# A change to a kernel

A Trainium2 kernel in raw Bass. Each change is traced through the code before it is run; then its result is given, and at the end why.

## The inputs

From the reference program:

~~~python
D_MODEL = 1024
BATCH = 1
SEQ = 256
DEPTH = 1
HEAD_DIM = 64
MOBA_HEADS = 4
MOBA_BLOCK = 256
MOBA_TOPK = 3
MOBA_Q_CHUNK = 32
FOX_HEADS = 4
ATTN_Q_BLOCK = 128
CONV_CH = 256
CONV_K = 31
MLA_HEADS = 4
MLA_Q_LORA = 256
MLA_KV_LORA = 128
MLA_NOPE = 64
MLA_ROPE = 32
MLA_V = 64
ROPE_THETA = 10000.0
BRANCH_W = 256
N_BRANCH = 4
N_GROUPS = 4
EXPERTS_PER_GROUP = 8
N_EXPERTS = N_GROUPS * EXPERTS_PER_GROUP
TOPK_IN_GROUP = 2
EXPERT_FF = 256
MOE_ROW_BLOCK = 128
NORM_EPS = 1e-6
NEG_INF = -1e30
MOBA_W = MOBA_HEADS * HEAD_DIM
FOX_W = FOX_HEADS * HEAD_DIM
IN_COLS = 3 * MOBA_W + 3 * FOX_W + FOX_HEADS + 2 * CONV_CH + MLA_Q_LORA + MLA_KV_LORA + MLA_ROPE
kernel_name = "hybrid_moba_fox_conv_mla_hmoe"
_drawn_inputs = setup_inputs
def setup_inputs(seed: int = 0) -> dict:
    key = jax.random.key(seed)
    ks = jax.random.split(key, 26)
    f32 = jnp.float32
    nrm = lambda k, shape, sc: jax.random.normal(k, shape, f32) * sc
    L = DEPTH
    return {
        "x": nrm(ks[0], (BATCH, SEQ, D_MODEL), 1.0),
        "norm1_g": 1.0 + nrm(ks[1], (L, D_MODEL), 0.02),
        "w_in": nrm(ks[2], (L, D_MODEL, IN_COLS), D_MODEL ** -0.5),
        "b_forget": 4.0 + nrm(ks[3], (L, FOX_HEADS), 0.5),
        "conv_w": nrm(ks[4], (L, CONV_K, CONV_CH), CONV_K ** -0.5),
        "conv_b": nrm(ks[5], (L, CONV_CH), 0.02),
        "conv_ln_g": 1.0 + nrm(ks[6], (L, CONV_CH), 0.02),
        "conv_ln_b": nrm(ks[7], (L, CONV_CH), 0.02),
        "mla_gq": 1.0 + nrm(ks[8], (L, MLA_Q_LORA), 0.02),
        "mla_wuq": nrm(ks[9], (L, MLA_Q_LORA, MLA_HEADS * (MLA_NOPE + MLA_ROPE)), MLA_Q_LORA ** -0.5),
        "mla_gkv": 1.0 + nrm(ks[10], (L, MLA_KV_LORA), 0.02),
        "mla_wukv": nrm(ks[11], (L, MLA_KV_LORA, MLA_HEADS * (MLA_NOPE + MLA_V)), MLA_KV_LORA ** -0.5),
        "w_gate": nrm(ks[12], (L, N_BRANCH, D_MODEL, D_MODEL), D_MODEL ** -0.5),
        "b_gate": nrm(ks[13], (L, N_BRANCH, D_MODEL), 0.02),
        "w_branch": nrm(ks[14], (L, N_BRANCH, BRANCH_W, D_MODEL), BRANCH_W ** -0.5),
        "w_out": nrm(ks[15], (L, D_MODEL, D_MODEL), D_MODEL ** -0.5),
        "norm2_g": 1.0 + nrm(ks[16], (L, D_MODEL), 0.02),
        "w_router_group": nrm(ks[17], (L, D_MODEL, N_GROUPS), D_MODEL ** -0.5),
        "b_router_group": nrm(ks[18], (L, N_GROUPS), 0.01),
        "w_router_expert": nrm(ks[19], (L, D_MODEL, N_EXPERTS), D_MODEL ** -0.5),
        "b_router_expert": nrm(ks[20], (L, N_EXPERTS), 0.01),
        "w_exp_gate": nrm(ks[21], (L, N_EXPERTS, D_MODEL, EXPERT_FF), D_MODEL ** -0.5),
        "w_exp_up": nrm(ks[22], (L, N_EXPERTS, D_MODEL, EXPERT_FF), D_MODEL ** -0.5),
        "w_exp_down": nrm(ks[23], (L, N_EXPERTS, EXPERT_FF, D_MODEL), EXPERT_FF ** -0.5),
        "final_g": 1.0 + nrm(ks[24], (D_MODEL,), 0.02),
    }
def setup_inputs(seed=0):
    import zlib
    import numpy as np
    out = dict(_drawn_inputs(seed))
    spreads = {}
    factors = {'conv_ln_b': 15.98,
     'mla_gq': 3.167,
     'mla_gkv': 4.641,
     'b_gate': 3.142,
     'b_router_group': 14.304,
     'b_router_expert': 27.202,
     'final_g': 23.252,
     'b_forget': 24.696,
     'conv_b': 5.073,
     'conv_ln_g': 8.0,
     'norm2_g': 4.47}
    for name, (base, spread) in spreads.items():
        noise = np.random.default_rng([zlib.crc32(name.encode()), seed]).standard_normal(out[name].shape)
        drawn = base * np.exp(spread * noise) if base else spread * noise
        out[name] = __import__('jax').numpy.asarray(drawn.astype(out[name].dtype))
    for name, factor in factors.items():
        out[name] = (out[name] * factor).astype(out[name].dtype)
    return out
~~~

## The kernel

This version passes the check below. Parts that the changes do not touch are left out, as marked.

~~~python
from contextlib import ExitStack
import numpy as np
import concourse.bass as bass
from concourse import mybir
F32 = mybir.dt.float32
F32R = mybir.dt.float32r
I32 = mybir.dt.int32
ALU = mybir.AluOpType
ACT = mybir.ActivationFunctionType
AXX = mybir.AxisListType.X
P = 128
D = 1024
T = 256
TT = T // P
KD = D // P
# ... lines 16 to 29 left out
STEP_FROM = (0, 4, 16, 8, 12, 24)
STEPS = len(STEP_FROM)
GROUPS = 2 * STEPS
# ... lines 33 to 45 left out
PARTW = 4 * 260
NPART = 4
# ... lines 48 to 69 left out
for _n, _c in (("ident", P), ("tri", 256), ("iota", STEP_SLOTS), ("down", EG),
# ... lines 71 to 75 left out
def shape_tables():
# ... lines 77 to 95 left out
    put("down", np.arange(EG) - 100)
    return t
def after(engine, semaphore, value):
    if not isinstance(value, int) or value > 0:
        engine.wait_ge(semaphore, value)
def trunk_kernel(nc, A, out):
    ctx = ExitStack()
    with ctx:
# ... lines 104 to 108 left out
        def alias(name, of, at, n, dt):
            return nc.alloc_sbuf_tensor_at(name, [P, n], dt, offset=placed[of] + 4 * at)[:, :]
        names = """params_in ident_in tables_in norm_in wmla_in bias_in router_in
# ... lines 112 to 121 left out
            rank_ps total_ps counts_sb sel_ready gather_ps xe_ready key_ready columns_ps places_ready rows_ps order_ready over_ready
            wselt_ps selt_sb hid_ps gate_ps hid_t hid_ready hidt_ps hidt_sb y_ps y_hi y_split o_ps
# ... lines 124 to 135 left out
        def area(at, n):
            return EX[:, mixer_area + at:mixer_area + at + n]
# ... lines 138 to 157 left out
        def carver(area_ap, size):
            used = [0]
            def carve(n, start=None):
                if start is not None:
# ... lines 162 to 215 left out
        HTTV = mo(512)
        HTT = HTTV.rearrange("p (a j c) -> p a j c", a=2, j=2)
# ... lines 218 to 281 left out
        HGB = vv(32)
        kept = carver(PAR[:, 2:NROWS], NROWS - 2)
        POS, KEPT_OG, KEPT_OE1, KEPT_OE2 = kept(NE), kept(TT * NG), kept(TT * EG), kept(TT * EG)
        CNT = HGB
        UNITS_OF = BR[:, 0:1 + MAX_UNITS]
        gap = (EXTRA_AT - MISC_AT) // 2
        LIST = alias("expert_list", "w_parts", MISC_AT, gap, I32)
        dd = carver(alias("destinations", "w_parts", MISC_AT + gap, gap, F32), gap)
        WGT = dd(4).rearrange("p (c t) -> p c t", c=2)
        DEST = dd(4).rearrange("p (c t) -> p c t", c=2)
        OVER = dd(4).rearrange("p (c t) -> p c t", c=2)
        AT = dd(4 * STEPS).rearrange("p (n c t) -> p n c t", c=2, t=TT)
        def rope_row(head):
            return 64 * (head % 2) + 32 * (head // 2)
        def par(name, i=0):
            c = ROWS[name] + i
            return PAR[:, c:c + 1]
        bank = [ctx.enter_context(nc.psum_tensor(f"bank{i}", [P, 512], F32)) for i in range(8)]
        PA, PB, BRB, S0, S1, PT, PV, MISC = bank
        OUT = (S0, S1, PT, PV)
        HT = (PA, PB, BRB, MISC)
# ... lines 303 to 309 stand in the diff
        out_v = out[0].rearrange("(t p) d -> p t d", p=P)
        w_in_v = A["w_in"][0].rearrange("(p k) n -> p k n", k=KD)
        w_out_v = A["w_out"][0].rearrange("(m p) n -> p m n", p=P)
        e_gate = A["w_exp_gate"][0].rearrange("e (p k) f -> e p (k f)", k=KD)
        e_up = A["w_exp_up"][0].rearrange("e (p k) f -> e p (k f)", k=KD)
        e_down = A["w_exp_down"][0].rearrange("e (p j) d -> e p (j d)", j=2)
        def unit_dma(n):
            raw = RAW[n % NRAW]
            if n < NIN:
                _, a, b = W_IN_UNITS[n]
                return raw[:, 0:8 * (b - a)].rearrange("p (k n) -> p k n", k=8), w_in_v[:, :, a:b]
            if n < NIN + NGATE:
                g = n - NIN
                i, u = BRANCHES[g // 4], g % 4
                cols = slice(u * 256, u * 256 + 256)
                return (raw[:, 0:2048].rearrange("p (k n) -> p k n", k=8),
                        A["w_gate"][0, i].rearrange("(p k) n -> p k n", k=8)[:, :, cols])
            u = n - NIN - NGATE
            return raw[:, 0:2048].rearrange("p (m n) -> p m n", m=2), w_out_v[:, 2 * u:2 * u + 2, :]
        def branch_dma(g):
            i, u = BRANCHES[g // 4], g % 4
# ... lines 331 to 334 left out
        def part(w, q, cols=slice(0, 1024)):
            at = (q % NPART) * PARTW
            return w[:, at + cols.start:at + cols.stop]
# ... lines 338 to 353 left out
        def part_slice(w, q, where):
            a, b, k = where
            if k is None:
                return part(w, q, slice(a, b))
            return part(w, q).rearrange("p (k n) -> p k n", k=k)[:, :, a:b]
        def tiles(n, pair):
            at = STEP_FROM[n]
            if at < WIDE:
                return [(at + 2 * pair + e, CAP_WIDE * e, CAP_WIDE) for e in range(2)]
            return [(at + 4 * pair + e, CAP_NARROW * e, CAP_NARROW) for e in range(4)]
        LOADS = []
        for g in range(GROUPS):
            for position, _, _ in tiles(g // 2, g % 2):
                LOADS += [(position, 0, g), (position, 1, g)]
            if g not in (0, GROUPS - 2):
                for early in range(g - 1 if g in (1, GROUPS - 1) else g, g + 1):
                    LOADS += [(position, 2, early) for position, _, _ in tiles(early // 2, early % 2)]
        LOAD_OF = {(position, kind): i for i, (position, kind, _) in enumerate(LOADS)}
        FIRST_SORTED = min(i for i, (position, _, _) in enumerate(LOADS) if position >= STATIC)
        LAST = len(LOADS)
        HALVED = range(LAST - 4, LAST)
        def given_back(i):
            _, kind, g = LOADS[i - RING]
            return (min(LOAD_OF[position, 0] for position, _, _ in tiles(g // 2, g % 2)), kind) if kind < 2 else (i - RING, kind)
        ISSUE = sorted(range(RING, LAST), key=given_back)
        def landed(i):
            return 16 * (i // RING + 1)
        def ring_loads(r):
            return len(range(r, len(LOADS), RING))
        def wide(pair, k):
# ... lines 384 to 391 stand in the diff
        ranks_read = {}
        block = ctx.enter_context(nc.Block())
        def f32(ap):
            return ap.bitcast(F32)
        def stripes(ap):
            return ap.rearrange("p (q k) -> p k q", k=KD)
        def by_k(ap):
            return ap.rearrange("p (k q) -> p k q", k=KD)
        @block.sync
        def _(sp):
            for t in range(TT):
                sp.dma_start(H[:, t, :], x_v[:, t, :]).then_inc(x_tile_in[t], 16)
            def load_unit(n):
                if n >= NRAW:
                    sp.wait_ge(s.w_lo, 2 * (n - NRAW) + 2)
                dst, src = unit_dma(n)
                if n:
                    sp.dma_start(dst, src).then_inc(raw_in[n % NRAW], 16)
                else:
                    sp.dma_start(dst[:, :, 0:P], src[:, :, 0:P]).then_inc(s.first_half, 16)
                    sp.dma_start(dst[:, :, P:2 * P], src[:, :, P:2 * P]).then_inc(raw_in[n % NRAW], 16)
# ... lines 413 to 475 left out
            def freed(i):
# ... lines 477 to 479 left out
                elif kind == 1:
# ... lines 481 to 551 left out
        def _(act):
# ... lines 553 to 565 left out
            def split_hi(q):
# ... lines 567 to 574 left out
                for where, raw in part_copies(q):
                    ins = nc.scalar.activation(part_slice(WH, q, where), raw, ACT.Copy)
# ... lines 577 to 579 left out
            for b in range(4):
                act.wait_ge(s.xt_ps, b + 1)
                for k in (2 * b, 2 * b + 1):
                    nc.scalar.activation(XH[:, k * T:(k + 1) * T], bank[4 + b][:, (k % 2) * T:(k % 2 + 1) * T], ACT.Copy,
# ... lines 584 to 596 left out
            def attend(p):
                b, hp = PAIRS[p]
                for h in range(2):
# ... lines 600 to 602 left out
                    nc.scalar.activation((PTS, PTS2)[h], (PT, MISC)[h][:, 0:384], ACT.Copy).then_inc(s.pt_sb, 1)
                act.wait_ge(s.pv_ps, 2 * p + 2)
                nc.scalar.activation(YT[b][:, hp, :], PV[:, 0:T], ACT.Copy).then_inc(s.attn_ready, 1)
            def projection(n):
# ... lines 607 to 610 left out
                if kind.endswith("q"):
                    nc.scalar.activation(flat(Q[b]), pb[:, :], ACT.Copy).then_inc(s.proj_evac, 1)
                else:
                    act.wait_ge(s.zeros_ready, 2)
                    for h in range(HEADS):
                        r = slice(64 * (h % 2), 64 * (h % 2) + 64)
                        ins = nc.scalar.activation(KB[b][r, h, :], pb[r, (h // 2) * T:(h // 2 + 1) * T], ACT.Copy)
                    ins.then_inc(s.proj_evac, 1)
            def merged_hi(m):
                act.wait_ge(s.merged, NGATE - 8 + m // 2 + 1)
                for i in (m, m + 1):
                    nc.scalar.activation(MH[:, i * T:(i + 1) * T], M[:, i * T:(i + 1) * T], ACT.Copy, scale=0.5)\
                        .then_inc(s.merge_hi, 1)
            def branch_x_hi(i):
# ... lines 625 to 633 left out
                nc.scalar.activation(BXH, YT[b], ACT.Copy).then_inc(s.branch_x_hi, 1)
            def branch_w_hi(g):
# ... lines 636 to 640 left out
                nc.scalar.activation(BWH[g % 2], BRAW[g % NRAW].rearrange("p (j n) -> p j n", j=2), ACT.Copy)\
                    .then_inc(s.branch_w_hi, 1)
            split_hi(1)
            for n in range(NIN + NGATE + 1):
# ... lines 645 to 657 left out
                if n == 1:
                    act.wait_ge(s.part_done, 2)
                    nc.scalar.activation(flat(CQ), PA[:, :], ACT.Copy)
                    nc.scalar.activation(TMPA, PA[:, :], ACT.Square).then_inc(s.cq_step, 1)
                if n == 2:
                    act.wait_ge(s.part_done, 4)
                    nc.scalar.activation(CKV, PB[:, 0:T], ACT.Copy)
# ... lines 665 to 676 left out
                if n == 6:
                    act.wait_ge(s.part_done, 12)
                    act.wait_ge(s.kpe_ps, 1)
                    nc.scalar.activation(TMPB, PB[:, :], ACT.Copy).then_inc(s.conv_a_sb, 1)
# ... lines 681 to 684 left out
                if n == 10:
                    act.wait_ge(s.part_done, 20)
                    nc.scalar.activation(VM[:, 0, :], PB[:, 0:T], ACT.Copy)
                    nc.scalar.activation(VM[:, 1, :], MISC[:, 0:T], ACT.Copy).then_inc(s.proj_evac, 1)
# ... lines 689 to 713 left out
            for t in range(TT):
# ... lines 715 to 720 left out
                def residual_hi():
                    act.wait_ge(s.h_rstd, t + 1)
                    nc.scalar.activation(by_k(XH[:, t * D:(t + 1) * D]), stripes(H[:, t, :]), ACT.Copy, scale=RS[:, t:t + 1])\
                        .then_inc(s.hs_hi, 1)
                residual_root()
                residual_hi()
                if t == 0:
                    for quarter in range(3):
                        act.wait_ge(s.hst_ps, quarter + 1)
                        nc.scalar.activation(M[:, quarter * 512:(quarter + 1) * 512], HT[quarter][:, :], ACT.Copy).then_inc(s.hst_sb_act, 1)
            act.wait_ge(s.total_ps, 1)
            nc.scalar.activation(CNT, S0[:, 0:NE], ACT.Copy).then_inc(s.counts_sb, 1)
            act.wait_ge(s.router_exp, 1)
            nc.scalar.activation(RB[:, 8:16], RB[:, 0:8], ACT.Exp).then_inc(s.router_exp, 1)
            act.wait_ge(s.router_exp, 3)
            nc.scalar.activation(RB[:, 18:20], RB[:, 16:18], ACT.Exp).then_inc(s.router_exp, 1)
            def tanh_gate(n, pair):
                after(act, s.hid_ps, n * 2 + pair + 1)
                if not (isinstance(n, int) and n == 0):
                    after(act, s.hid_ready, n * 2 + pair)
                nc.scalar.activation(TH[:, pair, :], hidden_bank(n, pair)[:, 0:FF], ACT.Tanh, scale=0.5).then_inc(s.hid_t, 1)
# ... lines 742 to 748 stand in the diff
                for k in (2 * b, 2 * b + 1):
                    nc.scalar.activation(M[:, k * T:(k + 1) * T], src[:, (k % 2) * T:(k % 2 + 1) * T], ACT.Copy,
                                         scale=G2[:, k:k + 1]).then_inc(s.xe_ready, 1)
            def step(n, gathering=False):
                tanh_gate(n, 0)
                y_high(n, 0, 0)
# ... lines 755 to 776 stand in the diff
                take_gathered(0, b, bank[b])
            first_step()
            for n in range(1, STEPS - 1):
                step(n, True)
            count = act.value_load(LIST[0:1, NE:NE + 1], min_val=0, max_val=MAX_OVER)
            n = STEPS - 1
            tanh_gate(n, 0)
            act.wait_ge(s.final_g_ps, 1)
            for half in range(2):
                nc.scalar.activation(FG[:, half * 512:half * 512 + 512], (STEP_Y, SPARE)[half][:, :], ACT.Copy)\
                    .then_inc(s.final_g_ready, 1)
            tanh_gate(n, 1)
            act.wait_ge(s.warm, 2)
            warm_roots()
            y_high(n, 0, 0)
            y_high(n, 0, 1)
            act.wait_ge(s.y_ps, n * 4 + 3)
            nc.scalar.activation(LAST_Y[:, 0, :], HIDDEN[:, :], ACT.Copy, scale=WS[:, 1:2]).then_inc(s.y_hi, 1)
            def square(t, half, total):
                return nc.scalar.activation(SQUARES[2 * half + t], ACC[2 * t + half][:, :], ACT.Square, accum_out=total[:, t:t + 1])
            act.wait_ge(s.half_added, 1)
            square(0, 0, SS).then_inc(s.final_sq, 1)
            act.wait_ge(s.y_ps, n * 4 + 4)
            nc.scalar.activation(LAST_Y2[:, 0:T], STEP_Y[:, 0:T], ACT.Copy, scale=WS[:, 1:2]).then_inc(s.y_hi, 1)
            act.wait_ge(s.half_added, 2)
            square(1, 0, SS).then_inc(s.final_sq, 1)
            with act.If(count > 0):
                with act.Fori(0, count) as j:
                    for b in range(4):
                        take_gathered(j + STEPS, b, gather_bank(STEPS, b))
                    step(j + STEPS)
                act.wait_ge(s.o_ps, count * 4 + 2 * GROUPS)
# ... lines 809 to 817 left out
            for t in range(TT):
                act.wait_ge(s.o_ps, count * 4 + (2 * GROUPS - 1 + t))
# ... lines 820 to 823 left out
            for t in range(TT):
                act.wait_ge(s.final_rstd, t + 1)
                nc.scalar.activation(YOUT[:, t, 0:512], YOUT[:, t, 0:512], ACT.Copy, scale=RS[:, t:t + 1]).then_inc(s.first_half_out, 1)
        @block.vector
        def _(dve):
# ... lines 829 to 865 left out
            def logits(p):
# ... lines 867 to 873 left out
                for h in range(2):
# ... lines 875 to 880 left out
                    elif b == 1:
# ... lines 882 to 924 left out
            for n in range(NIN + NGATE + 1):
# ... lines 926 to 976 left out
                if n == 5:
                    dve.wait_ge(s.kpe_ps, 1)
                    for h in range(HEADS):
                        at = rope_row(h)
                        ins = V.tensor_copy(KPE[at:at + 32, h, :], S1[at:at + 32, 0:T])
# ... lines 982 to 985 left out
                    for h in range(HEADS):
                        at = 64 * (h % 2)
                        r = slice(at, at + HEADS)
                        ins = V.tensor_scalar(CB[r, h, :], MISC[r, T:2 * T], TABS[r, at + h:at + h + 1], -8.0, ALU.mult, ALU.mult)
# ... lines 990 to 1079 left out
            def below(n):
                return tab("down")[:, 0:n]
# ... lines 1082 to 1153 left out
            def order_places():
                dve.wait_ge(s.columns_ps, 1)
                olink(V.tensor_copy(COLS[some, :], STEP_Y[some, 64:66]))
# ... lines 1157 to 1162 left out
            def order_rows():
                dve.wait_ge(s.places_ready, 2)
                dve.wait_ge(s.rows_ps, 1)
                olink(V.tensor_copy(POS, STEP_Y[:, 128:128 + NE]))
                V.tensor_copy(LIST[0:1, 0:NE], STEP_Y[0:1, 96:96 + NE]).then_inc(s.order_ready, 1)
# ... lines 1168 to 1227 left out
                for t in range(TT):
                    V.tensor_tensor(WSEL[:, t, :].rearrange("p (e c) -> p e c", e=QUAD),
                                    f32(SEL[:, t, :]).rearrange("p (e c) -> p e c", e=QUAD),
                                    WT[:, t, n * QUAD:(n + 1) * QUAD].unsqueeze(2).to_broadcast([P, QUAD, CAP_WIDE]), ALU.mult)\
                        .then_inc(s.wsel_ready, 1)
            def place(n, part, place):
                after(dve, s.wselt_ps, n * 2)
                after(dve, s.gather_ps, n * 4)
                slot = tab("iota")[:, 0:STEP_SLOTS]
                for t in range(TT):
                    V.tensor_scalar(SEL[:, t, :], slot, place(0, t), None, ALU.is_equal).then_inc(s.sel_part, 1)
                    V.tensor_scalar(WSEL[:, t, :], slot, place(0, t), WGT[:, 0, t:t + 1], ALU.is_equal, ALU.mult)\
                        .then_inc(s.wsel_part, 1)
                    if t:
                        after(dve, s.wsel_ready, n * 2 + 1)
                    V.tensor_scalar(WSEL2, slot, place(1, t), WGT[:, 1, t:t + 1], ALU.is_equal, ALU.mult).then_inc(s.wsel_part, 1)
                    after(dve, s.sel_part, part * 2 + t + 1)
                    V.scalar_tensor_tensor(SEL[:, t, :], slot, place(1, t), f32(SEL[:, t, :]), ALU.is_equal, ALU.add)\
                        .then_inc(s.sel_chain, 1)
                    after(dve, s.wsel_part, part * 4 + 2 * t + 2)
# ... lines 1248 to 1254 stand in the diff
                after(dve, s.hid_t, n * 2 + pair + 1)
                V.scalar_tensor_tensor(TH[:, pair, :], TH[:, pair, :], 1.0, hidden_bank(n, pair)[:, 0:FF], ALU.add, ALU.mult)\
                    .then_inc(s.step_chain, 1)
                after(dve, s.step_chain, n * 2 + pair + 1)
                V.scalar_tensor_tensor(TH[:, pair, :], TH[:, pair, :], 0.5, hidden_bank(n, pair)[:, FF:2 * FF], ALU.mult, ALU.mult)\
                    .then_inc(s.hid_ready, 1)
            def hidden_t(n, pair):
                after(dve, s.hidt_ps, n * 2 + pair + 1)
                V.tensor_copy(HTT[:, pair, :, :], turned_bank(n, pair)[:, 0:T].rearrange("p (j c) -> p j c", j=2))\
                    .then_inc(s.hidt_sb, 1)
            def slot_weights(n, pair):
                after(dve, s.wselt_ps, n * 2 + pair + 1)
                V.reduce_max(WS[:, pair:pair + 1], TURNED[:, 0:T], AXX).then_inc(s.slot_weight, 1)
                after(dve, s.slot_weight, n * 2 + pair + 1)
                V.tensor_scalar(SELT[:, pair, :], TURNED[:, 0:T], 0.0, None, ALU.is_gt).then_inc(s.selt_sb, 1)
            def step(n, select_next=None):
                hidden(n, 0)
                hidden_t(n, 0)
                slot_weights(n, 1)
                y_low(n, 0, 0)
                y_low(n, 0, 1)
                if select_next is not None:
# ... lines 1277 to 1283 stand in the diff
            def select_sorted(n):
                olink(V.tensor_scalar(AT[:, n], DEST, -1.0 * STEP_SLOTS * n, None, ALU.add))
                place(n, n - 2, lambda c, t: AT[:, n, c, t:t + 1])
            for t in range(TT):
                token_ranks(t)
                quad(0, t)
            for half in range(2):
                residual_lo(1, half)
            dve.wait_ge(s.counts_sb, 1)
            order_keys()
            differences()
            router_weights()
            weigh_quad(0)
            order_places()
            for t in range(TT):
                quad(1, t)
            order_rows()
            hidden(0, 0)
            hidden_t(0, 0)
            slot_weights(0, 0)
            hidden(0, 1)
            slot_weights(0, 1)
            y_low(0, 0, 0)
            hidden_t(0, 1)
# ... lines 1308 to 1315 stand in the diff
                step(n, lambda: select_sorted(n + 1))
                if n == LIST_AFTER:
                    overflow_list(n)
            dve.wait_ge(s.over_ready, 1)
            count = dve.value_load(LIST[0:1, NE:NE + 1], min_val=0, max_val=MAX_OVER)
            n = STEPS - 1
            hidden(n, 0)
            hidden_t(n, 0)
            V.tensor_tensor(DIAGONAL.rearrange("p (q k) -> p q k", k=KD), ident.unsqueeze(2).to_broadcast([P, P, KD]),
                            FG_COLS.unsqueeze(1).to_broadcast([P, P, KD]), ALU.mult).then_inc(s.diagonal_ready, 1)
            slot_weights(n, 1)
            hidden(n, 1)
            hidden_t(n, 1)
            y_low(n, 0, 0)
            y_low(n, 0, 1)
            dve.wait_ge(s.y_hi, n * 4 + 3)
            V.scalar_tensor_tensor(LAST_Y[:, 1, :], HIDDEN[:, :], WS[:, 1:2], f32(LAST_Y[:, 0, :]), ALU.mult, ALU.subtract)\
                .then_inc(s.y_split, 1)
            def first_half(t):
                return V.tensor_tensor(YOUT[:, t, 0:512], ACC[2 * t][:, :], FG[:, 0:512], ALU.mult)
            dve.wait_ge(s.final_g_ready, 2)
# ... lines 1337 to 1339 left out
            V.tensor_scalar(LAST_Y2[:, T:2 * T], SPARE[:, 0:T], WS[:, 1:2], None, ALU.mult).then_inc(s.y_split, 1)
            dve.wait_ge(s.final_sq, 2)
            link(first_half(1))
            with dve.If(count > 0):
                with dve.Fori(0, count) as j:
                    place(j + STEPS, j + (STEPS - 2), lambda c, t: OVER[:, c, t:t + 1])
                    after(dve, s.sel_chain, j * 2 + (2 * STEPS + 2))
                    after(dve, s.wsel_ready, j * 2 + (2 * STEPS + 2))
                    V.tensor_scalar(OVER, OVER, -1.0 * STEP_SLOTS, None, ALU.add).then_inc(s.over_moved, 1)
                    after(dve, s.over_moved, j + 1)
                    slot_weights(j + STEPS, 0)
                    step(j + STEPS)
# ... lines 1352 to 1363 left out
        def _(pe):
# ... lines 1365 to 1477 left out
            for n in range(NIN + NGATE):
# ... lines 1479 to 1546 left out
                elif n == 9:
# ... lines 1548 to 1550 left out
                else:
# ... lines 1552 to 1554 left out
                    elif n == 4:
                        pe.wait_ge(s.fox_f, 1)
                    elif n == 5:
                        pe.wait_ge(s.proj_evac, 1)
                    elif n == 6:
                        pe.wait_ge(s.proj_evac, 2)
                    elif n == 7:
                        pe.wait_ge(s.conv_a_sb, 1)
                    elif n == 8:
                        pe.wait_ge(s.conv_t, 1)
                    elif n == NIN:
                        pe.wait_ge(s.proj_evac, 4)
                    elif n == NIN + 1:
                        pe.wait_ge(s.proj_evac, 5)
                    elif n > NIN + 1:
# ... lines 1570 to 1618 left out
            for t in range(TT):
                for k in range(KD):
# ... lines 1621 to 1623 left out
                    at = 64 * (k % 2)
                    ins = mm(S0[at:at + 64, t * P:(t + 1) * P], WRP[:, k, :], M[:, (t * KD + k) * P:(t * KD + k + 1) * P],
# ... lines 1626 to 1628 left out
            for t in range(TT):
                ins = mm(S0[:, TT * P + t * 36:TT * P + (t + 1) * 36], HALF_LOGITS[:, t * P:(t + 1) * P], BOTH_HALVES,
                         start=True, stop=True)
            ins.then_inc(s.logits_ps, 1)
            def keep_awake(b, count, columns=512):
                for _ in range(count):
                    mm(bank[b][:, 0:columns], M[:, 0:P], M[:, 0:columns], start=True, stop=True)
            for i, (t, half) in enumerate(OUT_ORDER):
                ins = mm(ACC[i][:, :], ident, H[:, t, half * 512:half * 512 + 512], start=True, stop=True)
            ins.then_inc(s.acc_ready, 1)
            pe.wait_ge(s.sel_ready, 1)
            o32 = RB[:, RB_O32:RB_O32 + TT * NE].rearrange("p (t e) -> p t e", t=TT)
            mm(PB[:, 0:NE], tri0, o32[:, 0, :], start=True, stop=True).then_inc(s.rank_ps, 1)
            mm(BRB[:, 0:NE], ones_mat, o32[:, 0, :], start=True, stop=False)
            mm(BRB[:, 0:NE], tri0, o32[:, 1, :], start=False, stop=True).then_inc(s.rank_ps, 1)
            mm(S0[:, 0:NE], ones_mat, o32[:, 0, :], start=True, stop=False)
            mm(S0[:, 0:NE], ones_mat, o32[:, 1, :], start=False, stop=True).then_inc(s.total_ps, 1)
            keep_awake(0, 1, T)
            xe = M[:, :].rearrange("p (k c) -> p k c", k=KD)
            xh4 = XH[:, :].rearrange("p (t k q) -> p t k q", t=TT, k=KD)
            xl4 = XL[:, :].rearrange("p (t k q) -> p t k q", t=TT, k=KD)
# ... lines 1650 to 1659 stand in the diff
                        sel = SEL[:, t, :]
                        mm(dst, xh4[:, t, k, :], sel, start=(t == 0), stop=False)
                        ins = mm(dst, xl4[:, t, k, :], sel, start=False, stop=(t == TT - 1))
                ins.then_inc(s.gather_ps, 1)
            def select_t(n, pair):
                if pair == 0:
                    after(pe, s.wsel_ready, n * 2 + 2)
                    after(pe, s.hidt_sb, n * 2)
                else:
                    after(pe, s.selt_sb, n * 2 + 1)
                for t in range(TT):
                    ins = transpose(TURNED[:, t * P:(t + 1) * P], WSEL[:, t, pair * P:(pair + 1) * P])
                ins.then_inc(s.wselt_ps, 1)
            def arrived(position, kind):
                i = LOAD_OF[position, kind]
                pe.wait_ge(exp_in[i % RING], landed(i))
            def order_columns():
                pe.wait_ge(s.key_ready, 1)
                mm(STEP_Y[0:NE, 64:65], KEY_ROW, ones_mat[0:1, 0:1], start=True, stop=True)
                mm(STEP_Y[0:NE, 65:66], tab("iota", slice(0, 1))[:, 0:NE], ones_mat[0:1, 0:1], start=True, stop=True)\
                    .then_inc(s.columns_ps, 1)
            def order_lists():
                pe.wait_ge(s.places_ready, 2)
                mm(STEP_Y[0:1, 96:96 + NE], COLUMNS[0:NE, 1:2], PLACES[0:NE, 1, :], start=True, stop=True)
                mm(STEP_Y[:, 128:128 + NE], ones_mat[0:NE, :], PLACES[0:NE, 2, :], start=True, stop=True).then_inc(s.rows_ps, 1)
            def hidden(n, pair, awake=None):
                if n:
                    after(pe, s.hid_ready, n * 2 + pair)
                if pair == 0 and n:
                    pe.wait_ge(s.xe_ready, n * 8 + KD)
                for up, signal in enumerate((s.gate_ps, s.hid_ps)):
                    for position, _, _ in tiles(n, pair):
                        arrived(position, up)
                        if awake is not None and not up:
                            keep_awake(awake, 1)
                    if n == 0 and pair and up:
                        hidden_t(0, 0)
                    for k in range(KD):
                        if n == 0 and pair == 0:
                            if not up:
                                pe.wait_ge(s.xe_ready, max(k + 1, 2))
                            if k == 4:
                                (order_columns, order_lists)[up]()
                        for position, at, width in tiles(n, pair):
                            x = xe[:, k, pair * P + at:pair * P + at + width]
                            w = ring_slot(LOAD_OF[position, up] % RING)[:, k * FF:(k + 1) * FF]
                            ins = mm(hidden_bank(n, pair)[at:at + width, up * FF:(up + 1) * FF], x, w,
                                     start=(k == 0), stop=(k == KD - 1), skip_group_check=True)
                    ins.then_inc(signal, 1)
            def over_hidden(n, pair, j):
                pe.wait_ge(s.hid_ready, n * 2 + pair)
                pe.wait_ge(s.xe_ready, n * 8 + KD)
                for slot in (2 * pair, 2 * pair + 1):
                    pe.wait_ge(exp_in[slot], j * 16 + 16 * (ring_loads(slot) + 1))
                for k in range(KD):
                    ins = mm(HIDDEN[:, :], xe[:, k, pair * P:(pair + 1) * P], wide(pair, k),
                             start=(k == 0), stop=(k == KD - 1))
                ins.then_inc(s.hid_ps, 1)
            def hidden_t(n, pair):
                after(pe, s.hid_ready, n * 2 + pair + 1)
                if pair:
                    after(pe, s.selt_sb, n * 2 + 2)
                h2 = TH[:, pair, :].rearrange("p (f j) -> p f j", j=2)
                for j in range(2):
                    ins = transpose(turned_bank(n, pair)[:, j * P:(j + 1) * P], h2[:, :, j])
                ins.then_inc(s.hidt_ps, 1)
            def down(n, pair, half, gathering=False):
                if half == 0:
                    after(pe, s.hidt_sb, n * 2 + pair + 1)
                    after(pe, s.y_split, n * 4 + 2 * pair)
                    if n == 0 and pair == 0:
                        pe.wait_ge(s.order_ready, 1)
                elif n == 0 and pair == 0:
                    pe.wait_ge(s.hid_ready, 2)
# ... lines 1734 to 1745 stand in the diff
                for position, at, width in tiles(STEPS - 1, 1):
                    w = ring_slot(LOAD_OF[position, 2] % RING)[:, j * D + columns.start:j * D + columns.stop]
                    ins = mm(bank_cols[at:at + width, :], HTT[:, 1, j, at:at + width], w,
                             start=(j == 0), stop=(j == 1), skip_group_check=True)
                return ins
            def last_step(n):
                select_t(n, 0)
                hidden(n, 0)
                scatter(n - 1, 1)
                hidden_t(n, 0)
                select_t(n, 1)
                pe.wait_ge(s.diagonal_ready, 1)
                mm(STEP_Y[:, :], ones_mat, DIAGONAL[:, 0:512], start=True, stop=True)
                pe.wait_ge(s.hidt_sb, n * 2 + 1)
                mm(SPARE[:, :], ones_mat, DIAGONAL[:, 512:D], start=True, stop=True).then_inc(s.final_g_ps, 1)
                pe.wait_ge(s.hid_ready, n * 2 + 1)
                keep_awake(0, AWAKE)
                pe.wait_ge(s.selt_sb, n * 2 + 2)
                hidden(n, 1, 2)
                pe.wait_ge(s.final_g_ready, 2)
                keep_awake(1, 2)
                hidden_t(n, 1)
                keep_awake(1, 2)
                down(n, 0, 0)
                down(n, 0, 1)
# ... lines 1771 to 1773 left out
                last_product(HIDDEN[:, :], slice(0, 512), 0)
                last_product(HIDDEN[:, :], slice(0, 512), 1).then_inc(s.y_ps, 1)
                scatter_half(n, 0, 1)
                pe.wait_ge(s.y_split, n * 4 + 3)
                for t in range(TT):
                    lhs = SELT[:, 1, t * P:(t + 1) * P]
                    mm(ACC[2 * t][:, :], lhs, LAST_Y[:, 0, :], start=False, stop=False, skip_group_check=True)
                    mm(ACC[2 * t][:, :], lhs, LAST_Y[:, 1, :], start=False, stop=True, skip_group_check=True).then_inc(s.half_added, 1)
                for position, _, _ in tiles(n, 1)[:-1]:
                    arrived(position, 2)
                pe.wait_ge(s.last_quarter, 16)
                last_product(STEP_Y[:, 0:T], slice(512, 768), 0)
                last_product(SPARE[:, 0:T], slice(768, 1024), 0)
                arrived(tiles(n, 1)[-1][0], 2)
                last_product(STEP_Y[:, 0:T], slice(512, 768), 1).then_inc(s.y_ps, 1)
                last_product(SPARE[:, 0:T], slice(768, 1024), 1).then_inc(s.last_ps, 1)
                for t in range(TT):
                    lhs = f32(SELT[:, 1, t * P:(t + 1) * P])
                    pe.wait_ge(s.y_hi, n * 4 + 4)
                    mm(ACC[2 * t + 1][:, 0:T], lhs, LAST_Y2[:, 0:T], start=False, stop=True, skip_group_check=True)
                    pe.wait_ge(s.y_split, n * 4 + 4)
                    mm(ACC[2 * t + 1][:, T:2 * T], lhs, LAST_Y2[:, T:2 * T], start=False, stop=True, skip_group_check=True)\
                        .then_inc(s.o_ps, 1)
            def over_down(n, pair, half, j):
                if half == 0:
                    pe.wait_ge(s.hidt_sb, n * 2 + pair + 1)
# ... lines 1800 to 1806 stand in the diff
            def scatter_part(n, pair, t, half):
                after(pe, s.y_split, n * 4 + 2 * pair + half + 1)
                lhs = SELT[:, pair, t * P:(t + 1) * P]
                mm(ACC[2 * t + half][:, :], lhs, y_part(0, half), start=False, stop=False, skip_group_check=True)
                ins = mm(ACC[2 * t + half][:, :], lhs, y_part(1, half), start=False, stop=True, skip_group_check=True)
                if half:
                    ins.then_inc(s.o_ps, 1)
            def scatter(n, pair):
                for t, half in OUT_ORDER:
                    scatter_part(n, pair, t, half)
            def scatter_half(n, pair, half):
                for t in range(TT):
                    scatter_part(n, pair, t, half)
            def step(n):
                if n:
                    select_t(n, 0)
                hidden(n, 0)
                if n:
                    scatter(n - 1, 1)
                hidden_t(n, 0)
                select_t(n, 1)
                down(n, 0, 0)
                down(n, 0, 1)
# ... lines 1830 to 1842 stand in the diff
                select_t(0, 0)
                down(0, 0, 0)
                select_t(0, 1)
# ... lines 1846 to 1857 stand in the diff
                pe.wait_ge(s.sel_chain, t + 1)
                for low, parts in enumerate((xh4, xl4)):
                    pe.wait_ge(*((s.hs_split, 2 * t + 2) if low else (s.hs_hi, t + 1)))
                    for k in range(KD):
                        if t == 0 and low == 0 and k == 4:
                            pe.wait_ge(s.router_chain, ranks_read[1])
                        if t == 0 and low == 0 and k == 6:
                            pe.wait_ge(s.counts_sb, 1)
                        ins = mm(first_gather(k), parts[:, t, k, :], SEL[:, t, :], start=(t == 0 and low == 0 and k % 2 == 0),
                                 stop=(t == TT - 1 and low == 1), skip_group_check=True)
                        if t == TT - 1 and low and k % 2:
                            ins.then_inc(s.gather_ps, 1)
            first_step()
            for n in range(1, STEPS - 1):
                step(n)
            count = pe.value_load(LIST[0:1, NE:NE + 1], min_val=0, max_val=MAX_OVER)
            last_step(STEPS - 1)
            with pe.If(count > 0):
                with pe.Fori(0, count) as j:
                    n = j + STEPS
                    pe.wait_ge(s.y_hi, n * 4)
                    pe.wait_ge(s.y_split, n * 4)
                    for b in range(4):
                        gather_part(n, b)
                    select_t(n, 0)
                    over_hidden(n, 0, j)
                    hidden_t(n, 0)
# ... lines 1885 to 1888 left out
                    scatter(n, 0)
                    hidden_t(n, 1)
                    over_down(n, 1, 0, j)
                    over_down(n, 1, 1, j)
                    scatter(n, 1)
# ... lines 1894 to 1912 left out
~~~

## The check

Each version is built for the chip and then run in the instruction-level simulator with its race detector on. The run must end, and the outputs must be finite and agree with the reference within bounds. A version can fail by a data race, a semaphore race, a deadlock, NaN or inf, wrong values, a read of memory that it has not written, or a refusal by the build. The simulator fills memory that was never written with NaN and refuses most reads of bytes that still belong to an earlier tile.

## Change 1, to the kernel above

~~~diff
--- before.py
+++ after.py
@@ -303,7 +303,9 @@
         HIDDEN, STEP_Y, TURNED, SPARE = bank[0:4]
         ACC = bank[4:8]
         def gather_bank(n, b):
-            return (HIDDEN, SPARE)[b % 2] if isinstance(n, int) and n == 1 else (SPARE, HIDDEN)[b % 2]
+            if isinstance(n, int) and n < STEPS:
+                return ((HIDDEN, HIDDEN, TURNED, HIDDEN) if n == 1 else (SPARE, STEP_Y, HIDDEN, HIDDEN))[b]
+            return (SPARE, HIDDEN)[b % 2]
         def hidden_bank(n, pair):
             return SPARE if isinstance(n, int) and n == 0 and pair else HIDDEN
         x_v = A["x"][0].rearrange("(t p) d -> p t d", p=P)
@@ -384,8 +386,9 @@
             return RING_PAIRS[pair].rearrange("p a (k f) -> p a k f", k=KD)[:, :, k, :]
         def y_part(low, half):
             return YP[:, low, half * 512:half * 512 + 512]
-        def y_bank(pair, half, gathering):
-            return STEP_Y if half == 0 or (pair == 1 and gathering) else SPARE
+        def y_bank(n, pair, half, gathering):
+            turned = pair and gathering and n > 0
+            return (SPARE, STEP_Y)[half] if turned else (STEP_Y, SPARE)[half]
         def turned_bank(n, pair):
             return TURNED if pair else HIDDEN if isinstance(n, int) and n == 0 else SPARE
         PAIRS = [(3, 0), (3, 1), (1, 0), (1, 1), (0, 0), (0, 1)]
@@ -742,7 +745,9 @@
             def y_high(n, pair, half, gathering=False):
                 after(act, s.y_ps, n * 4 + 2 * pair + half + 1)
                 after(act, s.selt_sb, n * 2 + pair + 1)
-                nc.scalar.activation(y_part(0, half), y_bank(pair, half, gathering)[:, :], ACT.Copy,
+                if gathering and half == 0:
+                    act.wait_ge(s.o_ps, n * 4 + 2)
+                nc.scalar.activation(y_part(0, half), y_bank(n, pair, half, gathering)[:, :], ACT.Copy,
                                      scale=WS[:, pair:pair + 1]).then_inc(s.y_hi, 1)
             def take_gathered(n, b, src):
                 after(act, s.gather_ps, n * 4 + b + 1)
@@ -755,22 +760,18 @@
                 y_high(n, 0, 1)
                 tanh_gate(n, 1)
                 if gathering:
-                    take_gathered(n + 1, 0, gather_bank(n + 1, 0))
-                    take_gathered(n + 1, 1, gather_bank(n + 1, 1))
-                y_high(n, 1, 0)
-                if gathering:
-                    take_gathered(n + 1, 2, gather_bank(n + 1, 2))
-                    take_gathered(n + 1, 3, gather_bank(n + 1, 3))
+                    for b in range(4):
+                        take_gathered(n + 1, b, gather_bank(n + 1, b))
+                y_high(n, 1, 0, gathering)
                 y_high(n, 1, 1, gathering)
             def first_step():
                 tanh_gate(0, 0)
                 tanh_gate(0, 1)
                 y_high(0, 0, 0)
                 y_high(0, 0, 1)
-                take_gathered(1, 0, gather_bank(1, 0))
-                y_high(0, 1, 0)
-                for b in range(1, 4):
+                for b in range(4):
                     take_gathered(1, b, gather_bank(1, b))
+                y_high(0, 1, 0, True)
                 y_high(0, 1, 1, True)
             act.wait_ge(s.router_in, 64)
             for b in range(4):
@@ -1248,7 +1249,7 @@
                     V.tensor_tensor(WSEL[:, t, :], WSEL[:, t, :], WSEL2, ALU.add).then_inc(s.wsel_ready, 1)
             def y_low(n, pair, half, gathering=False):
                 after(dve, s.y_hi, n * 4 + 2 * pair + half + 1)
-                V.scalar_tensor_tensor(y_part(1, half), y_bank(pair, half, gathering)[:, :],
+                V.scalar_tensor_tensor(y_part(1, half), y_bank(n, pair, half, gathering)[:, :],
                                        WS[:, pair:pair + 1], f32(y_part(0, half)),
                                        ALU.mult, ALU.subtract).then_inc(s.y_split, 1)
             def hidden(n, pair):
@@ -1277,7 +1278,7 @@
                     select_next()
                 hidden(n, 1)
                 hidden_t(n, 1)
-                y_low(n, 1, 0)
+                y_low(n, 1, 0, select_next is not None)
                 y_low(n, 1, 1, select_next is not None)
                 if select_next is not None:
                     slot_weights(n + 1, 0)
@@ -1308,8 +1309,8 @@
             y_low(0, 0, 1)
             weigh_quad(1)
             places()
-            y_low(0, 1, 0)
             destinations()
+            y_low(0, 1, 0, True)
             y_low(0, 1, 1, True)
             slot_weights(1, 0)
             for n in range(1, STEPS - 1):
@@ -1650,10 +1651,14 @@
             def gather_part(n, b):
                 if b == 0:
                     after(pe, s.sel_chain, n * 2 + 2)
-                if b == 1 and not (isinstance(n, int) and n == 1):
-                    pe.wait_ge(s.hid_ready, n * 2)
-                if b >= 2:
-                    pe.wait_ge(s.xe_ready, n * 8 + 2 * b - 2)
+                if isinstance(n, int):
+                    if (n == 1 and b == 1) or b == 3:
+                        pe.wait_ge(s.xe_ready, n * 8 + (2 if b == 1 else 4 if n == 1 else 6))
+                else:
+                    if b == 1:
+                        pe.wait_ge(s.hid_ready, n * 2)
+                    if b >= 2:
+                        pe.wait_ge(s.xe_ready, n * 8 + 2 * b - 2)
                 for k in (2 * b, 2 * b + 1):
                     dst = gather_bank(n, b)[:, (k % 2) * T:(k % 2 + 1) * T]
                     for t in range(TT):
@@ -1734,12 +1739,12 @@
                 if half == 0:
                     for position, _, _ in tiles(n, pair):
                         arrived(position, 2)
-                elif pair and gathering:
-                    pe.wait_ge(s.y_split, n * 4 + 3)
+                if pair and gathering and n:
+                    pe.wait_ge(s.xe_ready, n * 8 + KD + 2 + 2 * half)
                 for j in range(2):
                     for position, at, width in tiles(n, pair):
                         w = ring_slot(LOAD_OF[position, 2] % RING)[:, j * D + half * 512:j * D + half * 512 + 512]
-                        ins = mm(y_bank(pair, half, gathering)[at:at + width, :], HTT[:, pair, j, at:at + width], w,
+                        ins = mm(y_bank(n, pair, half, gathering)[at:at + width, :], HTT[:, pair, j, at:at + width], w,
                                  start=(j == 0), stop=(j == 1), skip_group_check=True)
                 ins.then_inc(s.y_ps, 1)
             def last_product(bank_cols, columns, j):
@@ -1800,7 +1805,7 @@
                     pe.wait_ge(s.y_split, n * 4 + 2 * pair)
                     pe.wait_ge(exp_in[4 + pair], j * 16 + 16 * (ring_loads(4 + pair) + 1))
                 for f in range(2):
-                    ins = mm(y_bank(pair, half, False)[:, :], HTT[:, pair, f, :],
+                    ins = mm(y_bank(n, pair, half, False)[:, :], HTT[:, pair, f, :],
                              ring_slot(4 + pair)[:, f * D + half * 512:f * D + half * 512 + 512],
                              start=(f == 0), stop=(f == 1))
                 ins.then_inc(s.y_ps, 1)
@@ -1830,13 +1835,13 @@
                 hidden(n, 1)
                 pe.wait_ge(s.y_split, n * 4 + 2)
                 gather_part(n + 1, 0)
+                gather_part(n + 1, 1)
+                hidden_t(n, 1)
+                gather_part(n + 1, 2)
+                down(n, 1, 0, True)
+                down(n, 1, 1, True)
+                gather_part(n + 1, 3)
                 scatter(n, 0)
-                hidden_t(n, 1)
-                gather_part(n + 1, 1)
-                down(n, 1, 0, True)
-                gather_part(n + 1, 2)
-                gather_part(n + 1, 3)
-                down(n, 1, 1, True)
             def first_step():
                 hidden(0, 0)
                 hidden(0, 1)
@@ -1846,12 +1851,12 @@
                 down(0, 0, 1)
                 hidden_t(0, 1)
                 gather_part(1, 0)
-                scatter(0, 0)
                 down(0, 1, 0, True)
+                down(0, 1, 1, True)
                 gather_part(1, 1)
                 gather_part(1, 2)
                 gather_part(1, 3)
-                down(0, 1, 1, True)
+                scatter(0, 0)
             def first_gather(k):
                 return bank[k // 2][:, (k % 2) * T:(k % 2 + 1) * T]
             for t in range(TT):
~~~

### Trace

1. Diff in order.
- `gather_bank`: for int n, step 1 uses (HIDDEN, HIDDEN, TURNED, HIDDEN). Steps 2 to 5 use (SPARE, STEP_Y, HIDDEN, HIDDEN).
- `y_bank` gains n. Pair 1 with gathering and n > 0 uses SPARE, then STEP_Y.
- ACT `y_high`: new wait on `o_ps` at n*4+2.
- ACT `step` and `first_step`: all four `take_gathered` come before `y_high(n, 1, 0)`.
- DVE: `y_low` uses the new banks, and `destinations()` moves ahead of `y_low(0, 1, 0)`.
- PE `gather_part`: new `xe_ready` waits, and the int case loses its `hid_ready` wait.
- PE `down`: the `y_split` n*4+3 wait is replaced by an `xe_ready` wait for n > 0.
- PE `over_down`: passes n.
- PE `step` and `first_step`: gathers, `down` and `scatter(n, 0)` reordered.

2. Middle trip, PE, n=2. `hidden(2, 1)` is followed by a wait for `y_split` 10, so `y_low(2, 0, 0)` and `y_low(2, 0, 1)` have finished reading STEP_Y and SPARE. `gather_part(3, 0)` writes SPARE and `gather_part(3, 1)` writes STEP_Y. Neither needs a further wait.

3. Is HIDDEN free for `gather_part(3, 2)` without the removed `hid_ready` wait? `hidden_t(2, 1)` stands directly before it and waits for `hid_ready` 6, the last DVE read of that pair, which itself follows the tanh through `hid_t`. HIDDEN is free.

4. `down(2, 1, 0)` writes SPARE after `xe_ready` 16+8+2 = 26. Takes for step 3 raise it from 24 by two each, so 26 means take 0 is done. `down(2, 1, 1)` writes STEP_Y at 28, after take 1. `gather_part(3, 3)` waits for 24+6 = 30, so take 2 has left HIDDEN. These three counts hold.

5. Does `y_high(2, 1, 0)` overwrite YP while `scatter(2, 0)` still reads it? `down` now precedes the scatter, so `y_ps` no longer protects it. Each scatter gives two `o_ps` increments; five scatters up to (2, 0) give 10 = 2*4+2, exactly the new wait. PE matmuls complete in program order, per the Trainium skill's page on TensorE. `y_high` half 1 follows on ACT, and `y_low` follows through `y_hi`. That reuse is ordered.

6. Cycle check, n=2. ACT's take 3 needs `gather_part(3, 3)`, which needs both `down(2, 1, *)`. Those need `hidt_sb` 6 and `y_split` 10, neither of which needs `y_high(2, 1, *)`. The scatter needs only `y_split` 10. DVE reaches `hidden_t(2, 1)` after `select_next`, whose `place(3)` waits for `wselt_ps` 6 and `gather_ps` 12, both earlier. No cycle appears.

7. Into step 3: `hidden(3, 0)` waits for `xe_ready` 32, clearing HIDDEN. `scatter(2, 1)` needs `y_split` 12, clearing SPARE before `hidden_t(3, 0)` and STEP_Y before `down(3, 0, 0)`. `select_t(3, 0)` writes TURNED, which in this trip held only `hidden_t(2, 1)`; its wait for `hidt_sb` 6 covers that.

8. First trip, PE. `down(0, 0, 0)` waited for `hidt_sb` 1, so HIDDEN, the turned bank of (0, 0), is free for `gather_part(1, 0)`. `down(0, 1, 0)` waits for `hidt_sb` 2 and `y_split` 2. `y_bank(0, 1, ...)` gives STEP_Y and SPARE because n > 0 is false, and `y_split` 2 clears both, so the missing wait on half 1 is harmless. `gather_part(1, 1)` waits for `xe_ready` 10 before it reuses HIDDEN.

9. `gather_part(1, 2)` writes TURNED. Its previous content is `hidden_t(0, 1)`, read by the DVE copy that raises `hidt_sb` to 2, already awaited. The write is legal. `gather_part(1, 3)` waits for `xe_ready` 12, i.e. take 1, before HIDDEN is rewritten.

10. Who reads TURNED afterwards? ACT's `take_gathered(1, 2, gather_bank(1, 2))` reads it in two activations, which raise `xe_ready` to 13 and 14. What is the next PE write of TURNED? After `gather_part(1, 3)` comes `scatter(0, 0)`, needing only `y_split` up to 2. Then `step(1)` opens with `select_t(1, 0)`, whose `transpose(TURNED[:, t * P:(t + 1) * P], ...)` writes columns 0 to 255.

11. Does any wait before that transpose reach 13 or 14? `select_t(1, 0)` waits for `wsel_ready` 4 and `hidt_sb` 2. `wsel_ready` 4 comes from `weigh_quad(1)`, which DVE runs after `y_low(0, 0, 1)`; DVE has then seen only `y_hi` 2, which precedes every step-1 take on ACT. `hidt_sb` 2 is earlier still. The strongest ACT fact PE holds is `xe_ready` 12. The wait for 16 is in `hidden(1, 0)`, after `select_t(1, 0)`. No path orders the ACT read before the transpose.

12. Could elapsed time separate them? Between take 2's start and the transpose stand eight gather matmuls and eight scatter matmuls, probably longer than two activations. That is duration, not order. The overlap is real in address: the first activation reads columns 0 to 255, the transposes write 0 to 255, and the second reads 256 to 511 of the same bank. The Trainium skill's page on PSUM requires guarding by bank and quadrant, since a TensorE write against a ScalarE read of one bank collides. The old step-1 mapping never put a gather in TURNED, so this pairing is new.

13. Remaining places. The last gathering trip, n=4, gathers 5 with waits 42, 44 and 46, and `last_step` waits for 48. Overflow trips keep SPARE/HIDDEN and the old waits; with gathering false, `y_bank` never evaluates `n > 0`. `destinations()` moving earlier crosses only a `y_low` of YP; its body is left out and no verdict rests on it. `y_high(0, 1, 0, True)` waits for `o_ps` 2, given by `scatter(0, 0)`, which does not wait for it.

14. Weighing: slots, counts and progress hold except for one pair. The transpose of `select_t(1, 0)` into TURNED is unordered with ACT's read of the third step-1 gather. Values would probably still come out right in simulated timing, so the failure depends on the race detector judging by ordering. The forecast is a data race on TURNED at the start of step 1.

Verdict before the run: it fails with a data race (chance of passing: 20 in 100).

### Result

The version failed with a data race.

~~~text
PsumBankConflict: PSUM bank conflict (core 0): PE WRITE(bank2) and the earlier Activation READ(bank2) both use PSUM bank 2, partitions 0-31, and nothing orders them: the earlier instruction is Activation instruction #236 and engine PE is only synchronized with Activation instructions through #234.
Prior Instruction I-1415 : ACT Activation out=[dt.float32@merged_t_set+1280:[[2048, 128], [1, 256]]] in=[dt.float32@bank2_set+256:[[512, 128], [1, 256]], 0, dt.float32@vectors_set+120:[[258, 128], [1, 1]], 0] func=ActivationFunctionType.Copy  update:S[xe_ready]++1
Current Instruction I-5021 :  PE Matmult wait:S[hidt_sb]>=2 out=[dt.float32@bank2_set:[[512, 128], [1, 128]]] in=[dt.float32@shape_tables_set:[[648, 128], [1, 128]], dt.float32@scratch_set:[[10180, 128], [1, 128]]] start_tensor_calc=True stop_tensor_calc=True is_transpose=True tile_size=(128, 128) tile_position=(0, 0) 
~~~

## Trying a fix

Step 11 found it: Activation #235 and #236 are the takes raising `xe_ready` to 13 and 14 (#236 writes M at 1280, k=5). PE's knowledge through #234 is count 12. I-5021 is the first transpose of `select_t(1, 0)`, columns 0 to 127.

~~~diff
--- before.py
+++ after.py
@@ -1858,4 +1858,5 @@
                 gather_part(1, 3)
                 scatter(0, 0)
+                pe.wait_ge(s.xe_ready, KD + 6)
             def first_gather(k):
                 return bank[k // 2][:, (k % 2) * T:(k % 2 + 1) * T]
~~~

KD + 6 is 14, so both reads of TURNED end before the transpose. ACT reaches them after `y_high(0, 0, 1)` and needs `gather_ps` 7, which PE has issued, so no cycle forms; increments 15 and 16 follow on ACT in order. Later gathers avoid TURNED. The main remaining risk is a hidden second fault, likely in the left-out body of `destinations()` after its move; the other printed bank and YP reuses recount as ordered. Chance of passing: 86 in 100.

The patched version passed the check.

The run confirms that a wait for `xe_ready` 14 cures the fault; the patched version was not run on a chip. PE now holds the transposes of `select_t(1, 0)` until the third take has ended, which gives up their overlap and nothing of the change. Inside `select_t`, before its transposes, the same wait for n = 1 and pair 0 would do as well. The forecast's doubt about the left-out `destinations()` was a guess, and no second fault showed.

## Why change 1 failed

The deciding rule is on the Trainium skill's page on PSUM: accesses of two engines to one bank and quadrant must be ordered, even where their columns differ. Before the change no gather for step 1 or later used TURNED; only the first gather, into `bank[0]` to `bank[3]`, did. On a chip (not run) an overlap in time raises `PSUM_COLLISION` and can return wrong data to the reader.

The trace in hindsight. The forecast was right, and by the true cause; steps 10 and 11 decided it. Step 7 is false where it says that TURNED held only `hidden_t(2, 1)` in that trip, but `select_t(2, 0)` and `select_t(2, 1)` also wrote it. `hidden_t(2, 1)` waits for `selt_sb` 6 before it writes there, so the `hidt_sb` 6 wait still covers the reuse.

Recounted: `o_ps` 10 after five scatters; waits 26, 28 and 30 around step 2; 42, 44, 46 and 48 at the end; eight gather and eight scatter matmuls before the transpose. Step 12's doubt, whether distance in time would excuse the pair, is settled: the detector goes by ordering. The patched version shows that the reorderings of steps 5, 6 and 13 pass the simulator. Step 13 left `destinations()` open because its body is not printed, and the verdict did not rest on it.

To carry over. When a change moves a PSUM intermediate to another bank, find the next access of that bank by another engine, across the step boundary too, and check that a wait before it orders it after the last evacuating read, directly or through other engines; a wait placed one call later does not.
